# A change to a kernel

A Trainium2 kernel in Tile. Each change is traced through the code before it is run; then its result is given, and at the end why.

## The inputs

From the reference program:

~~~python
D_MODEL = 1024
BATCH = 1
SEQ = 512
DEPTH = 1
DEC_BATCH = 1
DEC_SEQ = 1024
PAST_LEN = 128
N_MEM = 256
MIX_WIDTH = D_MODEL
RET_WIDTH = MIX_WIDTH // 2
RET_HEADS = 4
RET_HEAD_DIM = RET_WIDTH // RET_HEADS
RET_CHUNK = 128
SGU_WIDTH = MIX_WIDTH - RET_WIDTH
SGU_GROUPS = 4
SGU_GROUP_DIM = SGU_WIDTH // SGU_GROUPS
SGU_CHUNK = 128
XA_HEADS = 4
XA_HEAD_DIM = D_MODEL // XA_HEADS
D_FF = ((-(-8 * D_MODEL // 3)) + 255) // 256 * 256
W_IN_COLS = 4 * RET_WIDTH + 2 * SGU_WIDTH
ROPE_BASE = 10000.0
EPS = 1e-6
N_NORMS = 7
NORM_PRE_MIX, NORM_POST_MIX, NORM_PRE_XA, NORM_POST_XA, NORM_MEM, NORM_PRE_FFN, NORM_POST_FFN = range(N_NORMS)
kernel_name = "hybrid_retention_sgu_encoder"
_drawn_inputs = setup_inputs
def setup_inputs(seed: int = 0) -> dict:
    key = jax.random.key(seed)
    ks = jax.random.split(key, 20)
    nrm = jax.random.normal
    f32 = jnp.float32
    base_lg = jnp.log(1.0 - 2.0 ** (-5.0 - jnp.arange(RET_HEADS, dtype=f32)))
    return {
        "x_prompt": nrm(ks[0], (BATCH, SEQ, D_MODEL), f32),
        "x_sample": nrm(ks[1], (DEC_BATCH, DEC_SEQ, D_MODEL), f32),
        "mem_prompt": nrm(ks[2], (BATCH, N_MEM, D_MODEL), f32),
        "mem_sample": nrm(ks[3], (DEC_BATCH, N_MEM, D_MODEL), f32),
        "norm_w": 1.0 + 0.05 * nrm(ks[4], (DEPTH, N_NORMS, D_MODEL), f32),
        "w_in": nrm(ks[5], (DEPTH, D_MODEL, W_IN_COLS), f32) * D_MODEL ** -0.5,
        "ret_log_gamma": base_lg[None, None, :] * jnp.exp(0.1 * nrm(ks[6], (DEPTH, 2, RET_HEADS), f32)),
        "ret_gn_w": 1.0 + 0.05 * nrm(ks[7], (DEPTH, RET_WIDTH), f32),
        "sgu_norm_w": 1.0 + 0.05 * nrm(ks[8], (DEPTH, SGU_WIDTH), f32),
        "sgu_w": nrm(ks[9], (DEPTH, SGU_GROUPS, SGU_CHUNK, SGU_CHUNK), f32) * SGU_CHUNK ** -0.5,
        "sgu_b": 1.0 + 0.1 * nrm(ks[10], (DEPTH, SGU_GROUPS, SGU_CHUNK), f32),
        "w_out": nrm(ks[11], (DEPTH, MIX_WIDTH, D_MODEL), f32) * MIX_WIDTH ** -0.5,
        "xa_wq": nrm(ks[12], (DEPTH, D_MODEL, D_MODEL), f32) * D_MODEL ** -0.5,
        "xa_wkv": nrm(ks[13], (DEPTH, D_MODEL, 2 * D_MODEL), f32) * D_MODEL ** -0.5,
        "xa_wo": nrm(ks[14], (DEPTH, D_MODEL, D_MODEL), f32) * D_MODEL ** -0.5,
        "ffn_w_gu": nrm(ks[15], (DEPTH, D_MODEL, 2 * D_FF), f32) * D_MODEL ** -0.5,
        "ffn_w_down": nrm(ks[16], (DEPTH, D_FF, D_MODEL), f32) * D_FF ** -0.5,
    }
def setup_inputs(seed=0):
    import zlib
    import numpy as np
    out = dict(_drawn_inputs(seed))
    spreads = {}
    factors = {}
    for name, (base, spread) in spreads.items():
        noise = np.random.default_rng([zlib.crc32(name.encode()), seed]).standard_normal(out[name].shape)
        drawn = base * np.exp(spread * noise) if base else spread * noise
        out[name] = __import__('jax').numpy.asarray(drawn.astype(out[name].dtype))
    for name, factor in factors.items():
        out[name] = (out[name] * factor).astype(out[name].dtype)
    return out
~~~

## The kernel

This version passes the check below.

~~~python
import math
from collections import deque
from contextlib import ExitStack
import numpy as np
import concourse.bass as bass
from concourse import mybir
from concourse.masks import make_identity
from concourse._compat import with_exitstack
F32 = mybir.dt.float32
F32R = mybir.dt.float32r
AF = mybir.ActivationFunctionType
ALU = mybir.AluOpType
AX = mybir.AxisListType
P = 128
D = 1024
KT = D // P
NT = 12
SEQS = ((0, 4), (4, 8))
NF = 22
EPS = 1e-6
NP = 11
HALF = 3 * P
PRE_MIX, POST_MIX, PRE_XA, POST_XA, MEM, PRE_FFN, POST_FFN = range(7)
S_RET = 128.0 ** -0.5
S_XA = 256.0 ** -0.5
C_COS, C_SIN, C_P1, C_P2, C_COL = 0, 512, 1536, 1664, 1792
C_W = 1796
S_GN, S_SB, S_NW, S_W = 0, 4, 8, 8 + 7 * KT
class Part:
    def __init__(self, tiles):
        self.tiles = tiles
        self.units = [t[:, i * D : (i + 1) * D] for t in tiles for i in range(3)]
        self.free_ = deque(self.units)
    def alloc(self):
        u = self.free_.popleft()
        u_owner[id(u)] = (self, u)
        return u
u_owner = {}
def free(*units):
    for u in units:
        u_owner.pop(id(u))[0].free_.append(u)
class Ring:
    def __init__(self, slots):
        self.slots = slots
        self.i = -1
    def next(self):
        self.i = (self.i + 1) % len(self.slots)
        return self.slots[self.i]
def carve(units, *specs):
    room = [[u, 0] for u in units]
    out = []
    for w, n in specs:
        slots = []
        for _ in range(n):
            r = next(r for r in room if r[1] + w <= D)
            slots.append(r[0][:, r[1] : r[1] + w])
            r[1] += w
        out.append(Ring(slots))
    return out
@with_exitstack
def encoder_kernel(ctx: ExitStack, tc, x, xTp, xTs, mem, memT, norm_w, w_in, lg, small, sgu_nw, sgu_wT,
                   w_out, wq, wk, wv, wo, wgu, wd, cst, out_p, out_s):
    nc = tc.nc
    V, A, G, T = nc.vector, nc.scalar, nc.gpsimd, nc.tensor
    cpool = ctx.enter_context(tc.tile_pool(name="cpool", bufs=1))
    psp = ctx.enter_context(tc.tile_pool(name="psp", bufs=4, space=bass.MemoryType.PSUM))
    dram = ctx.enter_context(tc.tile_pool(name="dram", bufs=1, space=bass.MemoryType.DRAM))
    n_tag = [0]
    def big(tag, dtype):
        n_tag[0] += 1
        return cpool.tile([P, 3 * D], dtype, tag=tag, name=f"{tag}_{n_tag[0]}")
    RA, RB, RC, RX = (Part([big(f"{n}{i}", F32R) for i in range(3)]) for n in ("ra", "rb", "rc", "rx"))
    FA, FB, FC, FD, FE = (Part([big(n, F32)]) for n in ("fa", "fb", "fc", "fd", "fe"))
    def const(shape, name):
        return cpool.tile(shape, F32, tag=name, name=name)
    def mm():
        return psp.tile([P, 512], F32, tag="mm", name="mm")
    def sm():
        return psp.tile([P, 512], F32, tag="sm", name="sm")
    mixT = [dram.tile([P, KT, P], F32, tag=f"mixT{t}", name=f"mixT{t}") for t in range(NT)]
    oT = [dram.tile([P, KT, P], F32, tag=f"oT{b}", name=f"oT{b}") for b in range(NT)]
    x1d = [dram.tile([P, D], F32, tag=f"x1d{t}", name=f"x1d{t}") for t in range(NT)]
    x2d = [dram.tile([P, D], F32, tag=f"x2d{t}", name=f"x2d{t}") for t in range(NT)]
    kTd = [dram.tile([P, 512], F32, tag=f"kTd{t}", name=f"kTd{t}") for t in range(KT)]
    rsd = dram.tile([4, P], F32, tag="rsd", name="rsd")
    vd = [dram.tile([P, D], F32, tag=f"vd{t}", name=f"vd{t}") for t in range(4)]
    ident = const([P, P], "ident")
    make_identity(nc, ident)
    sml = const([P, S_W], "sml")
    lgt = const([P, 8], "lgt")
    neg_half = const([P, NT], "neg_half")
    V.memset(neg_half, -0.5)
    rs_x = const([P, NT], "rs_x")
    rs_xa = const([P, NT], "rs_xa")
    raw = Ring(list(FA.units))
    def nw(n, k):
        return sml[:, S_NW + n * KT + k : S_NW + n * KT + k + 1]
    def f32(ap):
        return ap.bitcast(F32)
    def split(src, hi, lo):
        A.activation(hi, src, AF.Copy)
        V.tensor_tensor(lo, src, f32(hi), op=ALU.subtract)
    def split_scaled(src, sc, hi, lo):
        A.activation(hi, src, AF.Identity, scale=sc)
        V.scalar_tensor_tensor(lo, src, sc, f32(hi), op0=ALU.mult, op1=ALU.subtract)
    def pair(*parts):
        got = []
        for p in parts * 2:
            while p.free_ and len(got) < 2:
                got.append(p.alloc())
        return tuple(got)
    def load_split(src, to):
        r = raw.next()
        nc.sync.dma_start(r, src)
        split(r, *to)
        return tuple(to)
    def mm3(ps, a, b, first, last):
        T.matmul(ps, lhsT=a[0], rhs=b[0], start=first, stop=False)
        T.matmul(ps, lhsT=a[0], rhs=b[1], start=False, stop=False)
        T.matmul(ps, lhsT=a[1], rhs=b[0], start=False, stop=last)
    uid = [0]
    def tiny(w, tag, bufs=4):
        uid[0] += 1
        return cpool.tile([P, w], F32, tag=tag, name=f"{tag}_{uid[0]}", bufs=bufs)
    def rsqrt(out, ms):
        w = out.shape[-1]
        t = tiny(w, f"rq{w}")
        V.tensor_scalar_add(t, ms, EPS)
        G.tensor_tensor(out, t, neg_half[:, :w], op=ALU.pow)
    def rms_of(sums, out):
        t = tiny(1, "rm1")
        V.tensor_scalar(t, sums[:, 0:1], sums[:, 1:2], 1.0 / D, op0=ALU.add, op1=ALU.mult)
        rsqrt(out, t)
    side = []
    def advance():
        for g in list(side):
            if next(g, side) is side:
                side.remove(g)
    def drain():
        while side:
            advance()
    def half(units, k):
        s = slice((k % 2) * 512, (k % 2) * 512 + 512)
        hi, lo = units[k // 2]
        return hi[:, s], lo[:, s]
    def ksl(pair, k):
        s = slice(k * P, (k + 1) * P)
        return pair[0][:, s], pair[1][:, s]
    cB, cC, sinT = FB.units
    cosT = cB[:, 0:512]
    DT = [cB[:, 512 + h * P : 640 + h * P] for h in range(4)]
    swT = cC[:, 0:512]
    snB = cC[:, 512:1024]
    u_units = FC.units + FD.units
    u_t = [u_units[t // 2][:, (t % 2) * 512 : (t % 2) * 512 + 512] for t in range(NT)]
    wk_units = FE.units
    xp, xu, W = [], [], []
    def xTk(k, t):
        if t < 4:
            p, o = xp[k // 2], (k % 2) * 512 + t * P
        else:
            p, o = xu[k], (t - 4) * P
        return p[0][:, o : o + P], p[1][:, o : o + P]
    def load_pairs(src, n):
        out = []
        for i in range(4):
            r = raw.next()
            nc.sync.dma_start(r, src[i])
            hi, lo = pair(RA)
            for j in range(2):
                s = slice(j * 512, (j + 1) * 512)
                split_scaled(r[:, s], nw(n, 2 * i + j), hi[:, s], lo[:, s])
            out.append((hi, lo))
            yield out
    def z_half(ps, t, a):
        for k in range(4 * a, 4 * a + 4):
            mm3(ps, xTk(k, t), half(W, k), k == 0, k == KT - 1)
    nc.sync.dma_start(sml, small)
    steady = raw.slots
    raw.slots = steady + wk_units + u_units
    first = [mm() for _ in range(4)]
    for i in range(4):
        rx, rw = raw.next(), raw.next()
        ux, uw = pair(RA), pair(RX, RC)
        xp.append(ux)
        W.append(uw)
        for j in range(2) if i == 0 else (None,):
            s = slice(0, D) if j is None else slice(j * 512, (j + 1) * 512)
            nc.sync.dma_start(rx[:, s], xTp[i][:, s])
            nc.sync.dma_start(rw[:, s], w_in[0, i][:, s])
        for j in range(2):
            s, k = slice(j * 512, (j + 1) * 512), 2 * i + j
            split_scaled(rx[:, s], nw(PRE_MIX, k), ux[0][:, s], ux[1][:, s])
            split(rw[:, s], uw[0][:, s], uw[1][:, s])
            for t in range(4):
                mm3(first[t], xTk(k, t), half(W, k), k == 0, k == KT - 1)
    ss_x = const([P, NT], "ss_x")
    def x_stats(t0, t1):
        for t in range(t0, t1):
            r = raw.next()
            nc.sync.dma_start(r, x[t])
            A.activation(r, r, AF.Square, accum_out=ss_x[:, t : t + 1])
        s = slice(t0, t1)
        V.tensor_scalar_mul(ss_x[:, s], ss_x[:, s], 1.0 / D)
        rsqrt(rs_x[:, s], ss_x[:, s])
    def u_out(t, ps):
        A.activation(u_t[t], ps, AF.Gelu_apprx_tanh, scale=rs_x[:, t : t + 1])
    x_stats(0, 4)
    raw.slots, raw.i = steady + wk_units, -1
    for t in range(4):
        u_out(t, first[t])
    first = [mm() for _ in range(4)]
    for k in range(KT):
        r = raw.next()
        nc.sync.dma_start(r, xTs[k])
        hi, lo = pair(RB, RC)
        split_scaled(r, nw(PRE_MIX, k), hi, lo)
        xu.append((hi, lo))
        for i in range(4):
            mm3(first[i], xTk(k, 4 + i), half(W, k), k == 0, k == KT - 1)
    x_stats(4, 8)
    for i in range(4):
        u_out(4 + i, first[i])
    x_stats(8, NT)
    raw.slots, raw.i = steady, -1
    nc.sync.dma_start(swT, sgu_wT)
    nc.sync.dma_start(snB, sgu_nw.partition_broadcast(P))
    nc.sync.dma_start(cosT, cst[:, C_COS : C_COS + 512])
    nc.sync.dma_start(sinT, cst[:, C_SIN : C_SIN + 1024])
    nc.sync.dma_start(lgt, lg.partition_broadcast(P))
    colc = const([P, 4], "colc")
    nc.sync.dma_start(colc, cst[:, C_COL : C_COL + 4])
    ss_m = const([P, 4], "ss_m")
    rs_m = const([P, 4], "rs_m")
    def mem_stats():
        for t in range(4):
            r = raw.next()
            nc.sync.dma_start(r, mem[t])
            A.activation(r, r, AF.Square, accum_out=ss_m[:, t : t + 1])
            yield
        V.tensor_scalar_mul(ss_m, ss_m, 1.0 / D)
        rsqrt(rs_m, ss_m)
        nc.sync.dma_start(rsd.rearrange("t p -> p t"), rs_m)
    side.append(mem_stats())
    def chunk_tiles(c, tiles, post):
        if tiles[0] in (0, 8) and c < 5:
            chunk_tiles.pre = [load_split(w_in[c + 1, i], pair(RX, RC, RA)) for i in range(2)]
        for i, t in enumerate(tiles):
            ps = mm()
            z_half(ps, t, 0)
            if t == NT - 1:
                for p in W[0:2]:
                    free(*p)
                if c < 5:
                    chunk_tiles.pre += [load_split(w_in[c + 1, j], pair(RX, RC, RA)) for j in (2, 3)]
            advance()
            z_half(ps, t, 1)
            if t == NT - 1:
                for p in W[2:4]:
                    free(*p)
                W.clear()
                W.extend(chunk_tiles.pre if c < 5 else [])
            g = post(i, t, ps)
            next(g, None)
            advance()
            side.append(g)
    vs_r, so_r = carve(wk_units, (512, 3), (512, 3))
    def post_u(i, t, ps):
        u_out(t, ps)
        yield
    def post_vs(i, t, ps):
        vg = vs_r.next()
        A.activation(vg, ps, AF.Gelu_apprx_tanh, scale=rs_x[:, t : t + 1])
        st = tiny(6, "bn6")
        V.bn_stats(st, vg)
        mv = tiny(2, "bn2")
        V.bn_aggr(mv, st)
        rs = tiny(1, "rs1")
        rsqrt(rs, mv[:, 1:2])
        V.tensor_scalar(vg, vg, mv[:, 0:1], rs, op0=ALU.subtract, op1=ALU.mult)
        G.tensor_tensor(vg, vg, snB, op=ALU.mult)
        yield
        yield
        sp = sm()
        for g in range(4):
            s = slice(g * P, (g + 1) * P)
            T.matmul(sp[:, s], lhsT=swT[:, s], rhs=vg[:, s], start=True, stop=True)
        so = u_t[t]
        for g in range(4):
            s = slice(g * P, (g + 1) * P)
            V.scalar_tensor_tensor(so[:, s], sp[:, s], sml[:, S_SB + g : S_SB + g + 1], so[:, s],
                                   op0=ALU.add, op1=ALU.mult)
        yield
        pt = sm()
        for g in range(4):
            s = slice(g * P, (g + 1) * P)
            T.transpose(pt[:, s], so[:, s], ident)
        m = so_r.next()
        A.activation(m, pt, AF.Copy)
        nc.sync.dma_start(mixT[t][:, 4:8, :], m.rearrange("p (k t) -> p k t", t=P))
    chunk_tiles(0, range(8, NT), post_u)
    chunk_tiles(1, range(NT), post_vs)
    drain()
    pk_units = FC.units + FD.units
    pks = carve(pk_units, (512, 12))[0].slots
    wk_units = FE.units + [cC]
    z_r, t1_r, t2_r, k_r, kf_r, st_r, rf_r, rb_r, m_r = carve(
        wk_units, (384, 3), (256, 3), (256, 2), (P, 2), (2 * P, 2), (P, 2), (P, 1), (P, 2), (P, 2))
    dec = const([P, 6, 4], "dec")
    pp = wk_units[3][:, 0 : 2 * P]
    nc.sync.dma_start(pp, cst[:, C_P1 : C_P1 + 2 * P])
    for h in range(4):
        lf, lb = lgt[:, h : h + 1], lgt[:, 4 + h : 5 + h]
        V.tensor_scalar_mul(DT[h], pp[:, 0:P], lf)
        V.scalar_tensor_tensor(DT[h], pp[:, P : 2 * P], lb, DT[h], op0=ALU.mult, op1=ALU.add)
        A.activation(DT[h], DT[h], AF.Exp)
        V.tensor_scalar_mul(DT[h], DT[h], S_RET)
        for i, l in enumerate((lf, lf, lb, lb)):
            A.activation(dec[:, i, h : h + 1], colc[:, i : i + 1], AF.Exp, scale=l)
    A.activation(dec[:, 4, :], lgt[:, 0:4], AF.Exp, scale=float(P))
    A.activation(dec[:, 5, :], lgt[:, 4:8], AF.Exp, scale=float(P))
    V.tensor_scalar_mul(dec[:, 1:3, :], dec[:, 1:3, :], S_RET)
    def ret_tile(h, c, n, t, ps, pk, rf):
        ef, kfs, kbs, eb, gf, gb = (dec[:, i, h : h + 1] for i in range(6))
        yp, qT, wb, sg = pk
        z = z_r.next()
        V.tensor_scalar_mul(z, ps[:, 0:384], rs_x[:, t : t + 1])
        A.activation(sg, ps[:, 384:512], AF.Silu, scale=rs_x[:, t : t + 1])
        t1, t2 = t1_r.next(), t2_r.next()
        zq = z[:, 0:256].rearrange("p (a s f) -> p s a f", a=2, s=2)
        t2q = t2.rearrange("p (a s f) -> p s a f", a=2, s=2)
        for s in range(2):
            o = c * P + s * 64
            G.tensor_tensor(t2q[:, s], zq[:, 1 - s],
                            sinT[:, o : o + 64].unsqueeze(1).broadcast_to([P, 2, 64]), op=ALU.mult)
        V.tensor_tensor(t1.rearrange("p (a f) -> p a f", f=64),
                        z[:, 0:256].rearrange("p (a f) -> p a f", f=64),
                        cosT[:, c * 64 : c * 64 + 64].unsqueeze(1).broadcast_to([P, 4, 64]), op=ALU.mult)
        V.tensor_tensor(t1, t1, t2, op=ALU.add)
        q, k, v = t1[:, 0:P], t1[:, P : 2 * P], z[:, 256:384]
        yield
        pa = sm()
        T.transpose(pa[:, 0:P], q, ident)
        T.transpose(pa[:, P : 2 * P], k, ident)
        A.activation(qT, pa[:, 0:P], AF.Copy)
        kT = k_r.next()
        A.activation(kT, pa[:, P : 2 * P], AF.Copy)
        kfb = kf_r.next()
        V.tensor_scalar_mul(kfb[:, 0:P], k, kfs)
        V.tensor_scalar_mul(kfb[:, P : 2 * P], k, kbs)
        yield
        T.matmul(pa[:, 256:384], lhsT=kT, rhs=qT, start=True, stop=True)
        sT = st_r.next()
        V.tensor_tensor(sT, pa[:, 256:384], DT[h], op=ALU.mult)
        pb = sm()
        if c > 0:
            T.matmul(pb[:, 256:384], lhsT=qT, rhs=rf, start=True, stop=True)
            T.matmul(pb[:, P : 2 * P], lhsT=kfb[:, P : 2 * P], rhs=v, start=True, stop=True)
            A.activation(wb, pb[:, P : 2 * P], AF.Copy)
        if c < n - 1:
            T.matmul(pb[:, 0:P], lhsT=kfb[:, 0:P], rhs=v, start=True, stop=True)
            if c == 0:
                V.tensor_copy(rf, pb[:, 0:P])
            else:
                V.scalar_tensor_tensor(rf, rf, gf, pb[:, 0:P], op0=ALU.mult, op1=ALU.add)
        yield
        T.matmul(pa[:, 384:512], lhsT=sT, rhs=v, start=True, stop=True)
        A.activation(yp, pa[:, 384:512], AF.Copy)
        if c > 0:
            V.scalar_tensor_tensor(yp, pb[:, 256:384], ef, yp, op0=ALU.mult, op1=ALU.add)
    def ret_back(h, t0, packs, tail):
        yield from tail
        yield
        n = len(packs)
        eb, gb = dec[:, 3, h : h + 1], dec[:, 5, h : h + 1]
        pend = deque()
        def finish():
            t, y = pend.popleft()
            pt = sm()
            T.transpose(pt[:, :P], y, ident)
            m = m_r.next()
            A.activation(m, pt[:, :P], AF.Identity, scale=sml[:, S_GN + h : S_GN + h + 1])
            nc.sync.dma_start(mixT[t][:, h, :], m)
        rb = None
        for c in range(n - 1, -1, -1):
            yp, qT, wb, sg = packs[c]
            if rb is not None:
                pb = sm()
                T.matmul(pb[:, 0:P], lhsT=qT, rhs=rb, start=True, stop=True)
                V.scalar_tensor_tensor(yp, pb[:, 0:P], eb, yp, op0=ALU.mult, op1=ALU.add)
            if c > 0:
                if rb is None:
                    rb = rb_r.next()
                    V.tensor_copy(rb, wb)
                else:
                    V.scalar_tensor_tensor(rb, rb, gb, wb, op0=ALU.mult, op1=ALU.add)
            st = tiny(6, "bn6")
            V.bn_stats(st, yp)
            mv = tiny(2, "bn2")
            V.bn_aggr(mv, st)
            rs = tiny(1, "rs1")
            rsqrt(rs, mv[:, 1:2])
            V.tensor_scalar(yp, yp, mv[:, 0:1], rs, op0=ALU.subtract, op1=ALU.mult)
            V.tensor_tensor(yp, yp, sg, op=ALU.mult)
            pend.append((t0 + c, yp))
            yield
            if len(pend) > 1:
                finish()
        yield
        while pend:
            finish()
    mT = []
    for h in range(4):
        for t0, n in SEQS:
            packs = []
            rf = rf_r.next()
            def post(c, t, ps):
                pk = pks[c if n == 4 else 4 + c if h % 2 == 0 else 11 - c]
                pk = tuple(pk[:, i * P : (i + 1) * P] for i in range(4))
                packs.append(pk)
                g = ret_tile(h, c, n, t, ps, pk, rf)
                return ret_back(h, t0, packs, g) if c == n - 1 else g
            chunk_tiles(2 + h, range(t0, t0 + n), post)
            if h == 3 and t0 == 0:
                for p in xp:
                    free(*p)
                for mT in load_pairs(memT, MEM):
                    pass
    for p in xu:
        free(*p)
    rsrow = sinT[:, 0:512]
    kv_r = Ring([sinT[:, 512:1024], cosT])
    nc.sync.dma_start(rsrow, rsd.rearrange("t p -> (t p)").partition_broadcast(P))
    wvs = [[load_split(wv[0, i], pair(RB)) for i in range(4)]]
    for c in range(2):
        w = wvs[c]
        if c == 0:
            wvs.append([load_split(wv[1, i], pair(RC)) for i in range(4)])
        for t in range(4):
            ps = mm()
            for k in range(KT):
                a = half(mT, k)
                mm3(ps, [q[:, t * P : (t + 1) * P] for q in a], half(w, k), k == 0, k == KT - 1)
                if k % 4 == 3:
                    advance()
            st = kv_r.next()
            A.activation(st, ps, AF.Identity, scale=rs_m[:, t : t + 1])
            nc.sync.dma_start(vd[t][:, c * 512 : c * 512 + 512], st)
        for p in w:
            free(*p)
    w_o = []
    nxt = load_split(wk[0], pair(RB))
    for d in range(KT):
        w = nxt
        if d + 1 < KT:
            nxt = load_split(wk[d + 1], pair(RB))
        w_o.append(load_split(w_out[d], (RX if d < 4 else RC).units[2 * (d % 4) : 2 * (d % 4) + 2]))
        ps = mm()
        for k in range(KT):
            mm3(ps, ksl(w, k), half(mT, k), k == 0, k == KT - 1)
            if k % 4 == 3:
                advance()
        free(*w)
        st = kv_r.next()
        V.tensor_tensor(st, ps, rsrow, op=ALU.mult)
        nc.sync.dma_start(kTd[d], st)
    drain()
    for p in mT:
        free(*p)
    BLOCKS = ((0, 1, 2, 3), (11, 10, 9, 8), (7, 6, 5, 4))
    PAIRS = ((0, 3), (1, 11), (2, 10), (9, 6), (8, 5), (7, 4))
    nb, *yu = FB.units
    y_r, = carve(yu, (512, 4))
    hT = [None] * 3
    def transposed(tiles, n, out, part):
        for kk in range(KT // 2):
            hi, lo = part.units[2 * kk : 2 * kk + 2]
            for j in range(2):
                k = 2 * kk + j
                pt = sm()
                for i, tl in enumerate(tiles):
                    T.transpose(pt[:, i * P : (i + 1) * P], tl[:, k * P : (k + 1) * P], ident)
                s = slice(j * 512, (j + 1) * 512)
                split_scaled(pt, nw(n, k), hi[:, s], lo[:, s])
            out.append((hi, lo))
            yield
    def project(src, w, n_post, res, dst, groups, a_r, xt_r, stat, use, ahead):
        nc.sync.dma_start(nb, norm_w[n_post].partition_broadcast(P))
        order = [t for b in groups for t in b]
        def fetch(t):
            return load_split(src[t].rearrange("p k t -> p (k t)"), a_r.next())
        def post(t, pss, xt, last):
            sq = tiny(2, "sq2")
            ys = [y_r.next(), y_r.next()]
            for i in range(2):
                A.activation(ys[i], pss[i], AF.Square, accum_out=sq[:, i : i + 1])
            rs = tiny(1, "rs1")
            rms_of(sq, rs)
            for i in range(2):
                s = slice(i * 512, i * 512 + 512)
                V.scalar_tensor_tensor(ys[i], pss[i], rs, nb[:, s], op0=ALU.mult, op1=ALU.mult)
                (V if last else G).tensor_tensor(xt[:, s], xt[:, s], ys[i], op=ALU.add)
            nc.sync.dma_start(dst[t], xt)
            sq = tiny(2, "sq2")
            for i in range(2):
                A.activation(ys[i], xt[:, i * 512 : i * 512 + 512], AF.Square, accum_out=sq[:, i : i + 1])
            stat(t, xt, sq)
        nxt = fetch(order[0])
        for bi, blk in enumerate(groups):
            tiles = []
            for t in blk:
                a = nxt
                pos = order.index(t)
                if pos + 1 < NT:
                    nxt = fetch(order[pos + 1])
                pss = [mm(), mm()]
                for k in range(KT):
                    ak = ksl(a, k)
                    for x0, x1, st, sp in ((0, 0, True, False), (0, 1, False, False), (1, 0, False, True)):
                        for i in range(2):
                            T.matmul(pss[i], lhsT=ak[x0], rhs=w[k][x1][:, i * 512 : i * 512 + 512],
                                     start=st and k == 0, stop=sp and k == KT - 1)
                    if pos == NT - 1:
                        if k == 3:
                            ahead()
                    if k % 4 == 3:
                        advance()
                    if k == 3:
                        xt = xt_r.next()
                        nc.sync.dma_start(xt, res[t])
                post(t, pss, xt, t == order[-1])
                tiles.append(xt)
            g = use(bi, tiles)
            next(g)
            side.append(g)
    def stat_xa(t, xt, sq):
        rms_of(sq, rs_xa[:, t : t + 1])
    wqs = []
    def load_wq(h, d):
        wqs.append(load_split(wq[2 * h + d], RX.units[3 * d : 3 * d + 2]))
    def ahead_xa():
        load_wq(0, 0)
        load_wq(0, 1)
    def use_xa(bi, tiles):
        hT[bi] = []
        yield
        yield
        yield from transposed(tiles, PRE_XA, hT[bi], (RA, RB, RC)[bi])
    project(mixT, w_o, POST_MIX, x, x1d, BLOCKS, Ring([(RA.units[8], RB.units[8]), (RX.units[8], RC.units[8])]),
            Ring(FC.units + FD.units), stat_xa, use_xa, ahead_xa)
    e_r, = carve(FE.units[:2], (512, 4))
    o_r = Ring([FE.units[2], FD.units[0]])
    w_o = []
    khs, vhs = [], []
    def load_k(h):
        r = raw.next()
        for d in range(2):
            nc.sync.dma_start(r[:, d * 512 : d * 512 + 512], kTd[2 * h + d])
        u = RX.units[6:8]
        split(r, *u)
        khs.append(u)
    def load_v(h):
        r = raw.next()
        for t in range(4):
            nc.sync.dma_start(r[:, t * 256 : t * 256 + 256], vd[t][:, h * 256 : h * 256 + 256])
        u = RX.units[5], RX.units[8]
        split(r, *u)
        vhs.append(u)
    def q_proj(bi, d, qh, w):
        ps = mm()
        for k in range(KT):
            mm3(ps, ksl(w, k), half(hT[bi], k), k == 0, k == KT - 1)
            if k % 4 == 3:
                advance()
        s = slice(d * 512, d * 512 + 512)
        split(ps, qh[0][:, s], qh[1][:, s])
    def scores(h, bi, qh):
        sq = 0 if bi == 0 else 1
        kh = khs[h]
        es = []
        for i2 in range(2):
            ps = sm()
            for j in range(2):
                i = 2 * i2 + j
                for d in range(2):
                    a = [q[:, d * 512 + i * P : d * 512 + i * P + P] for q in qh]
                    b = [q[:, d * 512 + sq * 256 : d * 512 + sq * 256 + 256] for q in kh]
                    mm3(ps[:, j * 256 : j * 256 + 256], a, b, d == 0, d == 1)
            mx = tiny(2, "mx2")
            V.reduce_max(mx, ps.rearrange("p (j m) -> p j m", j=2), axis=AX.X)
            e = e_r.next()
            sums = tiny(2, "sm2")
            sc = tiny(2, "sc2")
            for j in range(2):
                t = BLOCKS[bi][2 * i2 + j]
                V.tensor_scalar_mul(sc[:, j : j + 1], rs_xa[:, t : t + 1], S_XA)
            nbias = tiny(2, "nb2")
            V.scalar_tensor_tensor(nbias, mx, -1.0, sc, op0=ALU.mult, op1=ALU.mult)
            for j in range(2):
                s = slice(j * 256, j * 256 + 256)
                A.activation(e[:, s], ps[:, s], AF.Exp, scale=sc[:, j : j + 1], bias=nbias[:, j : j + 1],
                             accum_out=sums[:, j : j + 1])
            V.reciprocal(sums, sums)
            for j in range(2):
                s = slice(j * 256, j * 256 + 256)
                V.tensor_scalar_mul(e[:, s], e[:, s], sums[:, j : j + 1])
            es.append(e)
        return es
    def weights_T(es):
        for m in range(2):
            pt = sm()
            for i in range(4):
                o = (i % 2) * 256 + m * P
                T.transpose(pt[:, i * P : (i + 1) * P], es[i // 2][:, o : o + P], ident)
            s = slice(m * 512, m * 512 + 512)
            split(pt, pT[0][:, s], pT[1][:, s])
    def values(h, bi):
        sq = 0 if bi == 0 else 1
        o = o_r.next().rearrange("p (t d q) -> p t d q", t=4, d=2)
        for d in range(2):
            ps = mm()
            for m in range(2):
                vo = (2 * sq + m) * 256 + d * P
                mm3(ps, [q[:, vo : vo + P] for q in vhs[h]],
                    [q[:, m * 512 : m * 512 + 512] for q in pT], m == 0, m == 1)
            A.activation(o[:, :, d, :], ps.rearrange("p (t q) -> p t q", t=4), AF.Copy)
        for i, t in enumerate(BLOCKS[bi]):
            nc.sync.dma_start(oT[t][:, 2 * h : 2 * h + 2, :], o[:, i])
    qh, pT = (RA.units[8], RB.units[8]), (RX.units[2], RC.units[8])
    load_k(0)
    load_v(0)
    before = None
    for h in range(4):
        for bi in range(3):
            last = bi == 2
            q_proj(bi, 0, qh, wqs[2 * h])
            if last and h < 3:
                load_wq(h + 1, 0)
            if before is not None:
                weights_T(before[2])
            q_proj(bi, 1, qh, wqs[2 * h + 1])
            if last and h < 3:
                load_wq(h + 1, 1)
            if before is not None:
                values(*before[:2])
            if bi == 0 and h > 0:
                load_v(h)
            if h == 3 and bi < 2:
                w_o += [load_split(wo[4 * bi + i], (RA, RB)[bi].units[2 * i : 2 * i + 2]) for i in range(4)]
            before = (h, bi, scores(h, bi, qh))
            if last and h < 3:
                load_k(h + 1)
    drain()
    def finish_xa():
        yield
        weights_T(before[2])
        yield
        values(*before[:2])
    nrow = raw.slots.pop()
    raw.i = 0
    nc.sync.dma_start(nrow, norm_w[PRE_FFN].partition_broadcast(P))
    NAMES = ("A11", "S2", "A12", "S3", "S1", "A22", "S4")
    S = {}
    sd = {n: dram.tile([P, 4, HALF], F32, tag=f"sd{n}", name=f"sd{n}") for n in NAMES}
    def take_S():
        tiles = RC.tiles + RX.tiles[1:] + [big("fd", F32R), big("fe", F32R)]
        for n, t in zip(NAMES, tiles):
            S[n] = t[:, 0 : 4 * HALF], t[:, 4 * HALF : 8 * HALF]
    def s_views(n):
        return [q.rearrange("p (k t) -> p k t", t=HALF) for q in S[n]]
    def k4(ap):
        return ap.rearrange("p (k t) -> p k t", t=P)
    def use_ffn(i, tiles):
        g, j = divmod(i, 3)
        js = slice(j * P, (j + 1) * P)
        yield
        yield
        if i == 0:
            take_S()
        ps = []
        for a in range(2):
            for b in range(2):
                pt = sm()
                for k in range(4):
                    kk = 4 * b + k
                    T.transpose(pt[:, k * P : (k + 1) * P], tiles[a][:, kk * P : (kk + 1) * P], ident)
                ps.append(pt)
            yield
        p11, p12, p21, p22 = ps
        def emit(n, src, psum=False):
            if g == 0:
                hi, lo = s_views(n)
                split(k4(src), hi[:, :, js], lo[:, :, js])
                return
            if psum:
                c = y_r.next()
                A.activation(c, src, AF.Copy)
                src = c
            nc.sync.dma_start(sd[n][:, :, js], k4(src))
        emit("A11", p11, True)
        emit("A12", p12, True)
        t21, s1 = y_r.next(), y_r.next()
        A.activation(t21, p21, AF.Copy)
        V.tensor_tensor(s1, p22, t21, op=ALU.add)
        emit("S1", s1)
        emit("A22", p22, True)
        s2 = y_r.next()
        V.tensor_tensor(s2, s1, p11, op=ALU.subtract)
        emit("S2", s2)
        V.tensor_tensor(t21, p11, t21, op=ALU.subtract)
        emit("S3", t21)
        V.tensor_tensor(s1, p12, s2, op=ALU.subtract)
        emit("S4", s1)
    def stat_ffn(t, xt, sq):
        rs = tiny(1, "rs1")
        rms_of(sq, rs)
        V.scalar_tensor_tensor(xt, xt, rs, nrow, op0=ALU.mult, op1=ALU.mult)
    TS = {}
    queue = deque()
    t_r = Ring(RA.units[0:5])
    land = [raw.slots, FB.units[0:2]]
    tmps = [FB.units[2][:, 0:512], FB.units[2][:, 512:D], None, None]
    def load_raw(q):
        p, up = divmod(q % (2 * NP), 2)
        for i in range(2):
            nc.sync.dma_start(land[q % 2][i], wgu[up * NF + 2 * p + i])
    def sums(q):
        r, r2 = land[q % 2]
        b11, b21, b12, b22 = r[:, 0:512], r[:, 512:D], r2[:, 0:512], r2[:, 512:D]
        t1, t2, t3, t4 = tmps
        G.tensor_tensor(t1, b12, b11, op=ALU.subtract)
        G.tensor_tensor(t2, b22, t1, op=ALU.subtract)
        G.tensor_tensor(t3, b22, b12, op=ALU.subtract)
        G.tensor_tensor(t4, b21, t2, op=ALU.subtract)
        queue.extend((q, i, t) for i, t in enumerate((b11, t2, b21, t3, t1, t4, b22)))
    def make_T():
        if queue:
            q, i, src = queue.popleft()
            u = t_r.next()
            split(src, u[:, 0:512], u[:, 512:D])
            TS[q, i] = u
    def ahead_ffn():
        load_raw(0)
    side.append(finish_xa())
    project(oT, w_o, POST_XA, x1d, x2d, PAIRS, Ring([(RA.units[8], RB.units[8]), RX.units[0:2]]),
            Ring(FC.units), stat_ffn, use_ffn, ahead_ffn)
    tmps[2:] = [FA.units[2][:, 0:512], FA.units[2][:, 512:D]]
    sums(0)
    for _ in range(5):
        make_T()
    drain()
    ext = FC.tiles[0]
    hidden = RB.tiles[0]
    cs_r = Ring([t[:, i * HALF : (i + 1) * HALF] for t in [big("rb1", F32)] for i in range(8)])
    acc = [u for t in (big("rb2", F32), big("rx0", F32)) for u in Part([t]).units]
    wds = RA.units[5:7], RA.units[7:9]
    tiles_of = [[PAIRS[3 * g + i][j] for j in range(2) for i in range(3)] for g in range(2)]
    def down(first, pos):
        ps = [sm(), sm()]
        for f in range(2):
            o = f * 2 * 2 * HALF + pos * P
            a = hidden[:, o : o + P], hidden[:, 2 * HALF + o : 2 * HALF + o + P]
            for i in range(2):
                mm3(ps[i], a, [q[:, i * 512 : i * 512 + 512] for q in wds[f]], f == 0, f == 1)
        for i in range(2):
            s = acc[pos][:, i * 512 : i * 512 + 512]
            if first:
                A.activation(s, ps[i], AF.Copy)
            else:
                V.tensor_tensor(s, s, ps[i], op=ALU.add)
        return ps
    def final(g, pos, x_r, last):
        t = tiles_of[g][pos]
        a = acc[pos]
        xt = x_r.next()
        nc.sync.dma_start(xt, x2d[t])
        sq = tiny(2, "sq2")
        for i in range(2):
            j = jk_r.next()
            A.activation(j, a[:, i * 512 : i * 512 + 512], AF.Square, accum_out=sq[:, i : i + 1])
        rs = tiny(1, "rs1")
        rms_of(sq, rs)
        dst = out_p[t * P : (t + 1) * P, :] if t < 4 else out_s[(t - 4) * P : (t - 3) * P, :]
        for i in range(2):
            s = slice(i * 512, i * 512 + 512)
            V.scalar_tensor_tensor(a[:, s], a[:, s], rs, frow[:, s], op0=ALU.mult, op1=ALU.mult)
            (G if i == 0 and not last else V).tensor_tensor(a[:, s], a[:, s], xt[:, s], op=ALU.add)
            nc.sync.dma_start(dst[:, s], a[:, s])
    frow = ext[:, 0:D]
    x_r = Ring([ext[:, D : 2 * D]])
    jk_r = Ring([ext[:, 2 * D : 2 * D + 512], ext[:, 2 * D + 512 : 3 * D]])
    s_land = Ring([ext[:, 0 : 4 * HALF], ext[:, 4 * HALF : 8 * HALF]])
    NG = 2 * 2 * NP
    SV = {}
    pend = None
    for q in range(NG):
        g, r = divmod(q, 2 * NP)
        p, up = divmod(r, 2)
        c = {}
        if up == 0:
            gated = c
        for step in range(7):
            u = TS.pop((q, step))
            name = NAMES[step]
            ps = mm()[:, 0:HALF]
            for k in range(4):
                b = [v[:, k * HALF : (k + 1) * HALF] for v in S[name]]
                a = u[:, k * P : (k + 1) * P], u[:, 512 + k * P : 512 + (k + 1) * P]
                mm3(ps, a, b, k == 0, k == 3)
            if step == 0:
                c[11] = cs_r.next()
                A.activation(c[11], ps, AF.Copy)
            elif step == 1:
                c[12] = cs_r.next()
                V.tensor_tensor(c[12], c[11], ps, op=ALU.add)
            elif step == 2:
                V.tensor_tensor(c[11], c[11], ps, op=ALU.add)
            elif step == 3:
                c[22] = cs_r.next()
                V.tensor_tensor(c[22], c[12], ps, op=ALU.add)
            elif step == 4:
                p5 = ps
                V.tensor_tensor(c[12], c[12], ps, op=ALU.add)
            elif step == 5:
                c[21] = cs_r.next()
                V.tensor_tensor(c[21], c[22], ps, op=ALU.add)
                V.tensor_tensor(c[22], c[22], p5, op=ALU.add)
            else:
                V.tensor_tensor(c[12], c[12], ps, op=ALU.add)
            for n in {2: (11,), 5: (21, 22), 6: (12,)}.get(step, ()):
                if up == 0:
                    A.activation(c[n], c[n], AF.Silu)
                else:
                    G.tensor_tensor(c[n], c[n], gated[n], op=ALU.mult)
            if step == 0 and q + 1 < NG:
                load_raw(q + 1)
            if step == 2 and q + 1 < NG:
                sums(q + 1)
            make_T()
            if step in (2, 4, 6) and q > 1:
                pos = step // 2 - 1 + 3 * up
                down(p == 1, pos)
            if up and step == 3:
                for i in range(2):
                    nc.sync.dma_start(land[1][i], wd[2 * p + i])
            if r == 2 * NP - 1 and g == 0:
                t = s_land.next()
                nc.sync.dma_start(t, sd[name].rearrange("p k t -> p (k t)"))
                split(t, *S[name])
            if g == 1 and p == 0 and step in (2, 4, 6):
                pos = step // 2 - 1 + 3 * up
                if pos == 0:
                    nc.sync.dma_start(frow, norm_w[POST_FFN].partition_broadcast(P))
                final(0, pos, x_r, False)
        if up:
            for i in range(2):
                split(land[1][i], *wds[i])
            for n, o in ((11, 0), (21, HALF), (12, 4 * HALF), (22, 5 * HALF)):
                split(c[n], hidden[:, o : o + HALF], hidden[:, 2 * HALF + o : 3 * HALF + o])
    more = [u for t in RC.tiles[:1] for u in Part([big("rc0", F32)]).units]
    x_r = Ring([x_r.slots[0]] + more)
    for pos in range(6):
        down(False, pos)
        final(1, pos, x_r, pos == 5)
def _tables():
    f = np.float32
    half = 64
    inv = np.power(f(10000.0), -np.arange(half, dtype=f) / f(half)).astype(f)
    ang = np.arange(1024, dtype=f)[:, None] * inv[None, :]
    cos = np.cos(ang).astype(f).reshape(8, P, half).transpose(1, 0, 2).reshape(P, 512)
    sin = np.sin(ang).astype(f).reshape(8, P, half).transpose(1, 0, 2)
    sin = np.stack([-sin, sin], axis=2).reshape(P, 1024)
    i = np.arange(P, dtype=f)
    dist = i[None, :] - i[:, None]
    cols = np.stack([i + 1, P - 1 - i, i, P - i], axis=1)
    return np.concatenate([cos, sin, np.maximum(dist, 0), np.maximum(-dist, 0), cols], axis=1).astype(f)
def _layout(inp):
    c = np.ascontiguousarray
    a = {k: np.asarray(v) for k, v in inp.items()}
    x = np.concatenate([a["x_prompt"][0], a["x_sample"][0]], axis=0)
    mem = np.concatenate([a["mem_prompt"][0], a["mem_sample"][0]], axis=0)
    xT = x.T.reshape(KT, P, NT * P)
    w = a["w_in"][0]
    heads = [np.concatenate([w[:, g * 512 + h * P : g * 512 + h * P + P] for g in range(4)], axis=1)
             for h in range(4)]
    chunks = [w[:, 2048:2560], w[:, 2560:3072]] + heads
    def kpairs(m):
        return m.reshape(KT // 2, 2, P, 512).transpose(0, 2, 1, 3).reshape(KT // 2, P, D)
    def cols(m):
        n = m.shape[1] // P
        return c(m.reshape(KT, P, n, P).transpose(2, 1, 0, 3).reshape(n, P, D))
    nwv = a["norm_w"][0]
    small = np.concatenate([
        a["ret_gn_w"][0].reshape(4, P).T,
        a["sgu_b"][0].T,
        nwv.reshape(7 * KT, P).T,
    ], axis=1)
    wkv = a["xa_wkv"][0]
    return {
        "x": c(x.reshape(NT, P, D)),
        "xTp": c(xT[:, :, :512].reshape(4, 2, P, 512).transpose(0, 2, 1, 3).reshape(4, P, D)),
        "xTs": c(xT[:, :, 512:]),
        "mem": c(mem.reshape(4, P, D)),
        "memT": c(mem.T.reshape(4, 2, P, 512).transpose(0, 2, 1, 3).reshape(4, P, D)),
        "norm_w": c(nwv),
        "w_in": c(np.stack([kpairs(m) for m in chunks])),
        "lg": c(a["ret_log_gamma"][0].reshape(8)),
        "small": c(small),
        "sgu_nw": c(a["sgu_norm_w"][0]),
        "sgu_wT": c(a["sgu_w"][0].transpose(2, 0, 1).reshape(P, 512)),
        "w_out": c(a["w_out"][0].reshape(KT, P, D)),
        "wq": cols(a["xa_wq"][0]),
        "wk": cols(wkv[:, :D]),
        "wv": c(np.stack([kpairs(wkv[:, D + i * 512 : D + i * 512 + 512]) for i in range(2)])),
        "wo": c(a["xa_wo"][0].reshape(KT, P, D)),
        "wgu": cols(a["ffn_w_gu"][0]),
        "wd": c(a["ffn_w_down"][0].reshape(NF, P, D)),
        "cst": c(_tables()),
    }
_OUTS = [((512, D), "float32"), ((1024, D), "float32")]
def kernel(**inputs):
    import concourse.bacc as _bacc
    import concourse.tile as _tile
    from concourse.bass_utils import run_bass_kernel_spmd as _run
    nc = _bacc.Bacc("TRN2", target_bir_lowering=False, num_devices=1)
    arrays, args = {}, []
    for name, a in _layout(inputs).items():
        arrays[f"in_{name}_dram"] = a
        args.append(nc.dram_tensor(f"in_{name}_dram", a.shape, mybir.dt.from_np(a.dtype), kind="ExternalInput").ap())
    for i, (shape, dtype) in enumerate(_OUTS):
        dt = mybir.dt.from_np(np.dtype(dtype))
        args.append(nc.dram_tensor(f"out_{i}_dram", shape, dt, kind="ExternalOutput").ap())
    with _tile.TileContext(nc) as tc:
        encoder_kernel(tc, *args)
    r = _run(nc, [arrays], core_ids=[0])
    got = tuple(r.results[0][f"out_{i}_dram"][None] for i in range(len(_OUTS)))
    return got
~~~

## The check

Each version is built for the chip and then run in the instruction-level simulator with its race detector on. The run must end, and the outputs must be finite and agree with the reference within bounds. A version can fail by a data race, a semaphore race, a deadlock, NaN or inf, wrong values, a read of memory that it has not written, or a refusal by the build. The simulator fills memory that was never written with NaN and refuses most reads of bytes that still belong to an earlier tile. Tile gives a tile its slot at its first write; tiles of one tag take their slots in the order in which the code first writes them, while other ready work may be reordered; a deadlock over slots is found when the kernel is built.

## Change 1, to the kernel above

~~~diff
--- before.py
+++ after.py
@@ -470,7 +470,7 @@
     BLOCKS = ((0, 1, 2, 3), (11, 10, 9, 8), (7, 6, 5, 4))
     PAIRS = ((0, 3), (1, 11), (2, 10), (9, 6), (8, 5), (7, 4))
     nb, *yu = FB.units
-    y_r, = carve(yu, (512, 4))
+    y_r = Ring([yu[0][:, 0:512], yu[0][:, 512:D], yu[1][:, 0:512]])
     hT = [None] * 3
     def transposed(tiles, n, out, part):
         for kk in range(KT // 2):
@@ -521,8 +521,7 @@
                             T.matmul(pss[i], lhsT=ak[x0], rhs=w[k][x1][:, i * 512 : i * 512 + 512],
                                      start=st and k == 0, stop=sp and k == KT - 1)
                     if pos == NT - 1:
-                        if k == 3:
-                            ahead()
+                        ahead(k)
                     if k % 4 == 3:
                         advance()
                     if k == 3:
@@ -538,9 +537,10 @@
     wqs = []
     def load_wq(h, d):
         wqs.append(load_split(wq[2 * h + d], RX.units[3 * d : 3 * d + 2]))
-    def ahead_xa():
-        load_wq(0, 0)
-        load_wq(0, 1)
+    def ahead_xa(k):
+        if k == 3:
+            load_wq(0, 0)
+            load_wq(0, 1)
     def use_xa(bi, tiles):
         hT[bi] = []
         yield
@@ -675,6 +675,7 @@
         js = slice(j * P, (j + 1) * P)
         yield
         yield
+        yield
         if i == 0:
             take_S()
         ps = []
@@ -697,33 +698,34 @@
                 A.activation(c, src, AF.Copy)
                 src = c
             nc.sync.dma_start(sd[n][:, :, js], k4(src))
-        emit("A11", p11, True)
-        emit("A12", p12, True)
-        t21, s1 = y_r.next(), y_r.next()
+        t21, s1, s2 = y_r.next(), y_r.next(), y_r.next()
         A.activation(t21, p21, AF.Copy)
         V.tensor_tensor(s1, p22, t21, op=ALU.add)
         emit("S1", s1)
-        emit("A22", p22, True)
-        s2 = y_r.next()
         V.tensor_tensor(s2, s1, p11, op=ALU.subtract)
         emit("S2", s2)
         V.tensor_tensor(t21, p11, t21, op=ALU.subtract)
         emit("S3", t21)
         V.tensor_tensor(s1, p12, s2, op=ALU.subtract)
         emit("S4", s1)
+        emit("A11", p11, True)
+        emit("A12", p12, True)
+        emit("A22", p22, True)
     def stat_ffn(t, xt, sq):
         rs = tiny(1, "rs1")
         rms_of(sq, rs)
         V.scalar_tensor_tensor(xt, xt, rs, nrow, op0=ALU.mult, op1=ALU.mult)
     TS = {}
     queue = deque()
-    t_r = Ring(RA.units[0:5])
-    land = [raw.slots, FB.units[0:2]]
-    tmps = [FB.units[2][:, 0:512], FB.units[2][:, 512:D], None, None]
+    t_r = Ring(RA.units[3:8])
+    land = [raw.slots, None]
+    tmps = [yu[1][:, 512:D], None, None, nrow[:, 0:512]]
     def load_raw(q):
         p, up = divmod(q % (2 * NP), 2)
         for i in range(2):
             nc.sync.dma_start(land[q % 2][i], wgu[up * NF + 2 * p + i])
+    def sum4(q):
+        G.tensor_tensor(tmps[3], land[q % 2][0][:, 512:D], tmps[1], op=ALU.subtract)
     def sums(q):
         r, r2 = land[q % 2]
         b11, b21, b12, b22 = r[:, 0:512], r[:, 512:D], r2[:, 0:512], r2[:, 512:D]
@@ -731,7 +733,8 @@
         G.tensor_tensor(t1, b12, b11, op=ALU.subtract)
         G.tensor_tensor(t2, b22, t1, op=ALU.subtract)
         G.tensor_tensor(t3, b22, b12, op=ALU.subtract)
-        G.tensor_tensor(t4, b21, t2, op=ALU.subtract)
+        if q > 0:
+            sum4(q)
         queue.extend((q, i, t) for i, t in enumerate((b11, t2, b21, t3, t1, t4, b22)))
     def make_T():
         if queue:
@@ -739,21 +742,25 @@
             u = t_r.next()
             split(src, u[:, 0:512], u[:, 512:D])
             TS[q, i] = u
-    def ahead_ffn():
-        load_raw(0)
+    def ahead_ffn(k):
+        if k == 0:
+            load_raw(0)
+        elif k == 3:
+            t = big("ra0", F32)
+            land[1] = [t[:, 0:D], t[:, D : 2 * D]]
+            tmps[1:3] = [t[:, 2 * D : 2 * D + 512], t[:, 2 * D + 512 : 3 * D]]
+            sums(0)
+            for _ in range(5):
+                make_T()
     side.append(finish_xa())
     project(oT, w_o, POST_XA, x1d, x2d, PAIRS, Ring([(RA.units[8], RB.units[8]), RX.units[0:2]]),
             Ring(FC.units), stat_ffn, use_ffn, ahead_ffn)
-    tmps[2:] = [FA.units[2][:, 0:512], FA.units[2][:, 512:D]]
-    sums(0)
-    for _ in range(5):
-        make_T()
-    drain()
+    sum4(0)
     ext = FC.tiles[0]
     hidden = RB.tiles[0]
     cs_r = Ring([t[:, i * HALF : (i + 1) * HALF] for t in [big("rb1", F32)] for i in range(8)])
     acc = [u for t in (big("rb2", F32), big("rx0", F32)) for u in Part([t]).units]
-    wds = RA.units[5:7], RA.units[7:9]
+    wds = []
     tiles_of = [[PAIRS[3 * g + i][j] for j in range(2) for i in range(3)] for g in range(2)]
     def down(first, pos):
         ps = [sm(), sm()]
@@ -807,6 +814,7 @@
                 b = [v[:, k * HALF : (k + 1) * HALF] for v in S[name]]
                 a = u[:, k * P : (k + 1) * P], u[:, 512 + k * P : 512 + (k + 1) * P]
                 mm3(ps, a, b, k == 0, k == 3)
+            advance()
             if step == 0:
                 c[11] = cs_r.next()
                 A.activation(c[11], ps, AF.Copy)
@@ -853,6 +861,9 @@
                     nc.sync.dma_start(frow, norm_w[POST_FFN].partition_broadcast(P))
                 final(0, pos, x_r, False)
         if up:
+            if not wds:
+                t = big("fb", F32R)
+                wds += [(t[:, 0:D], t[:, D : 2 * D]), (t[:, 2 * D : 3 * D], RA.units[8])]
             for i in range(2):
                 split(land[1][i], *wds[i])
             for n, o in ((11, 0), (21, HALF), (12, 4 * HALF), (22, 5 * HALF)):
~~~

### Trace

**Step 1. Hunks in order.**
- `y_r` shrinks to three 512-wide slots: both halves of `yu[0]`, and `yu[1][:, 0:512]`.
- `ahead()` becomes `ahead(k)` on every k of the last position. `ahead_xa` guards k == 3.
- `use_ffn` gains a third leading `yield`. Its emits are reordered and it takes three `y_r` slots at once.
- `t_r` moves to `RA.units[3:8]`. `land[1]` starts as None. `tmps` becomes `[yu[1][:, 512:D], None, None, nrow[:, 0:512]]`. `sum4` is split out of `sums`.
- `ahead_ffn` loads raw 0 at k = 0. At k = 3 it makes a new `ra0` tile, sets `land[1]` and `tmps[1:3]`, runs `sums(0)` and five `make_T`.
- After `project`: `sum4(0)`, no `drain()`, `wds = []`.
- The step loop gains `advance()`.
- At the first `up`, a new tile `big("fb", F32R)` supplies three of the four `wds` units; the fourth is `RA.units[8]`.

**Step 2. `y_r` with three slots.** `post` takes two slots and finishes with them before returning. With g == 0, `use_ffn` takes t21, s1 and s2, which are all three and distinct; the A11, A12 and A22 emits read PSUM directly. With g == 1 the three copies come after the last use of t21, s2 and s1, and each `y_r.next()` reuses a slot whose earlier readers are already traced. The S formulas keep their operands: s1 = p22 + p21, s2 = s1 − p11, t21 = p11 − p21, s1 = p12 − s2. Sound.

**Step 3. `ahead_xa`.** Both loads still happen once, at k == 3, so nothing changes there.

**Step 4. Does the third `yield` let an `xt` slot be overwritten before its transposes?** The ring is three FC units. Pair 0 holds slots 0 and 1. `next(g)` reaches yield 1. The next tile's k = 3 advance reaches yield 2, then slot 2 is loaded. Its k = 7 reaches yield 3. The following tile's k = 3 advance transposes `tiles[0]` (slot 0), and only then does `xt_r.next()` take slot 0. At k = 7 slot 1 is transposed; slot 1 is taken one tile later. Each reader precedes its overwriter in the code, so this closes. Four `sm` banks are held until the emits one advance later, before the next pair's transposes ask for any.

**Step 5. Without `drain()`, are the last pairs finished in time?** Pair 4 emits at q = 0 step 0. Pair 5 goes through two yields at steps 0 and 1, transposes at 2 and 3, and emits at 4. `down` first takes `sm` at q = 2, and `sd` is read at q = 21. S was filled by pairs 0 to 2. All precede their readers.

**Step 6. The new `ra0` tile.** Old `RA.tiles[0]` holds units 0 to 2, which carry `w_o[0]` and half of `w_o[1]`. At the last position, `ahead(3)` follows the matmuls of k = 0 to 3, the last readers. `t_r` now uses units 3 to 7, in tiles 1 and 2, holding the rest of `w_o[1..3]`, also read by then. No later line names RA units 0 to 2. The old tile can be released.

**Step 7. Landing and sums.** `load_raw(0)` at k = 0 writes the two FA units of `raw.slots`; the last `fetch` was at position 10, so its splits are already traced. `sums(0)` at k = 3 writes `tmps[0..2]`. `nrow` is still read by the last `stat_ffn`, but only `tmps[3]` overlaps it, and `sum4(0)` is after `project`. Five `make_T` consume items 0 to 4; t4 is item 5, consumed at q = 0 step 0. Written before read.

**Step 8. The new `fb` tile: is the old one finished with?** `nb, *yu = FB.units`, and FB was built as `Part([big("fb", F32)])`, one tile of three units in a pool with `bufs=1`. So `yu[1]` is `FB.units[2]`, and `tmps[0]` is a view of the old `fb` tile. The changed lines assign only `tmps[1:3]`; the old assignment to `tmps[2:]` is gone. No line moves `tmps[0]`.

`t1, t2, t3, t4 = tmps` then `G.tensor_tensor(t1, b12, b11, ...)` therefore writes the old `fb` tile in every `sums(q + 1)`, for q = 0 to 42.

At the end of q = 1, `up` is 1 and `wds` is empty, so `big("fb", F32R)` is made, and `split(land[1][0], *wds[0])` writes it for the first time. By then items of q = 2 up to index 4 have been made (q = 1 step 6 makes item 4), so those t1 reads precede it. At q = 2 step 2, `sums(3)` writes t1 in the old tile again, and `make_T` later reads it.

**Step 9. Following the two tiles.** The tag has one slot. The new tile gets it at its first write, once the old tile is released, and the release depends on all accessors of the old tile, including `sums(3)` and those after it. `sums(3)` reads `land[1]`, filled by `load_raw(3)` at q = 2 step 0. That DMA overwrites `land[1]` holding the `wd` rows, and must come after the splits at the end of q = 1 that read them. The first of those splits writes the new `fb` tile.

The cycle is: split into new `fb` → release of old `fb` → `sums(3)` → `load_raw(3)` → the same split. Reordering cannot break it, since each edge is a data or slot dependency. It is not a stale read: the new tile never obtains the slot.

**Step 10. Remaining places.** `RA.units[8]` as the fourth `wds` unit lies in tile 2; `t_r` stops at unit 7, and the last position's `a` is `RX.units[0:2]`, so there is no overlap. `rb1`, `rb2` and `rx0` have no old accessor after their new tiles: the RB weights end with `project`, and `RX.units[2]` as `pT` ends with `finish_xa`. The new GpSimd operands are all SBUF.

**Step 11. Weighing.** The `ra0`, FC and `y_r` moves close. The `fb` tile is replaced while `tmps[0]` still lives in it, and the resulting wait cycle is certain on every schedule. A deadlock over slots is expected, found when the kernel is built.

Verdict before the run: it deadlocks (chance of passing: 4 in 100).

### Result

The version deadlocked.

~~~text
DeadlockException: Deadlock detected!
Tile rc0_25_16849 (needed by I-16962, InstDMACopy from kernel.py::783) is waiting for a slot of tag 'rc0' of pool 'cpool' (bufs=1); all of that tag's slots are held by rc0_7_69.
Tile fb_24_9258 (needed by I-9259, InstActivation from kernel.py::101) is waiting for a slot of tag 'fb' of pool 'cpool' (bufs=1); all of that tag's slots are held by fb_14_76.
If the tiles on a line above must be live at the same time, raise bufs= for their tag or give some of them another tag.
  line 944, in kernel: with _tile.TileContext(nc) as tc:
~~~

## Trying a fix

Steps 8 and 9 found this: `fb_24_9258` cannot take the one slot held by `fb_14_76`, since `tmps[0]` stays there; the `rc0` line (`rc0_25_16849`, `rc0_7_69`) likely only follows. From `sums(1)` onwards t1 needs another home; `nrow[:, 512:D]` is free after `project`.

~~~diff
--- before.py
+++ after.py
@@ -757,4 +757,5 @@
             Ring(FC.units), stat_ffn, use_ffn, ahead_ffn)
     sum4(0)
+    tmps[0] = nrow[:, 512:D]
     ext = FC.tiles[0]
     hidden = RB.tiles[0]
~~~

`sums(0)` still uses the old `fb` half, and its t1 is consumed by the fifth `make_T`. Later sums write the upper half of `nrow`, whose last reader is the last `stat_ffn`. The old `fb` tile then has no accessor after pair 5's emits at q = 0 step 4, so its release no longer waits on `sums(3)`. No space is added. The remaining risk is another fault, hidden until now by the deadlock, in the moved `ra0` tile or the late emits; steps 5 to 7 hold on recounting. Chance of passing: 90 in 100.

The patched version passed the check.

The pass confirms that `tmps[0]` in old `fb` was the fault and that the `rc0` wait only followed from it. The patch cures the fault and gives up nothing of the change. "From `sums(1)` onwards t1 needs another home" is too early: `sums(1)` and `sums(2)`, with their t1 reads, precede the new `fb` tile, so `sums(3)` is the first that must move. No run tests the `ra0` or `y_r` hunk alone, and the patched version was not run on a chip.

## Why change 1 failed

A tag with one slot passes it on only after every accessor of the old tile, and an instruction that uses a view kept in a list is such an accessor. Here the accessor `sums(3)` itself waits, through `load_raw(3)`, for the split that first writes the new `fb` tile, so neither can go first. The rule comes from the given Tile behaviour, and the message shows the slot still held. In the original kernel t1 lived in `FB.units[2]` too, but no second `fb` tile was made, so nothing waited for that tile's release.

On a chip. The build stops while the instructions are being ordered, so no program exists and nothing reaches a chip.

The trace in hindsight. The forecast before the run was right, and steps 8 and 9 decided it. Recounted, `sums(q + 1)` runs for q = 0 to 42, q = 1 step 6 makes item 4 of q = 2, and pair 5 emits at q = 0 step 4; all hold. The trace did not mention the `rc0` wait, which was downstream of `fb`. The patched version, which differs only in the moved t1, shows that the `ra0` replacement, the three-slot `y_r` and the missing `drain()` together do not fail the check.

To carry over. When a new tile has to take over the slot of an older tile of its tag, list every view of the older tile, also those held in lists such as `tmps`, and check that no instruction that uses one of them waits, directly or through other instructions, for the new tile's first write.
